# A change to a kernel

A Trainium2 kernel in raw Bass for eight cores. Each change is traced through the code before it is run; then its result is given, and at the end why.

## The inputs

From the reference program:

~~~python
D_MODEL = 1024
BATCH = 8
SEQ = 2048
DEPTH = 1
MIX_WIDTH = D_MODEL
CONV_WIDTH = MIX_WIDTH // 2
CONV_K = 3
RET_WIDTH = MIX_WIDTH - CONV_WIDTH
RET_HEADS = 4
RET_HEAD_DIM = RET_WIDTH // RET_HEADS
RET_CHUNK = 128
ROPE_BASE = 10000.0
N_IN_COLS = 3 * CONV_WIDTH + 4 * RET_WIDTH
D_FF = -(-8 * D_MODEL // (3 * 256)) * 256
DN_ALPHA = float((2 * DEPTH) ** 0.25)
DN_BETA = float((8 * DEPTH) ** -0.25)
LN_EPS = 1e-5
N_MOD = 6
def setup_inputs(seed: int = 0) -> dict:
    key = jax.random.key(seed)
    ks = jax.random.split(key, 16)
    d = D_MODEL
    f32 = jnp.float32
    x = jax.random.normal(ks[0], (BATCH, SEQ, d), f32)
    c = jax.random.normal(ks[1], (BATCH, d), f32)
    ada_w = jax.random.normal(ks[2], (DEPTH, d, N_MOD * d), f32) * d ** -0.5
    ada_b = jax.random.normal(ks[3], (DEPTH, N_MOD * d), f32) * 0.01
    w_in = jax.random.normal(ks[4], (DEPTH, d, N_IN_COLS), f32) * d ** -0.5
    v_lo = 3 * CONV_WIDTH + 2 * RET_WIDTH
    w_in = w_in.at[:, :, v_lo:v_lo + RET_WIDTH].multiply(DN_BETA)
    conv_w = jax.random.normal(ks[5], (DEPTH, CONV_K, CONV_WIDTH), f32) * CONV_K ** -0.5
    w_out = jax.random.normal(ks[6], (DEPTH, MIX_WIDTH, d), f32) * MIX_WIDTH ** -0.5 * DN_BETA
    ln1_g = 1.0 + 0.01 * jax.random.normal(ks[7], (DEPTH, d), f32)
    ln1_b = 0.01 * jax.random.normal(ks[8], (DEPTH, d), f32)
    w_gate = jax.random.normal(ks[9], (DEPTH, d, D_FF), f32) * d ** -0.5
    w_up = jax.random.normal(ks[10], (DEPTH, d, D_FF), f32) * d ** -0.5
    w_down = jax.random.normal(ks[11], (DEPTH, D_FF, d), f32) * D_FF ** -0.5 * DN_BETA
    ln2_g = 1.0 + 0.01 * jax.random.normal(ks[12], (DEPTH, d), f32)
    ln2_b = 0.01 * jax.random.normal(ks[13], (DEPTH, d), f32)
    return {"x": x, "c": c, "ada_w": ada_w, "ada_b": ada_b, "w_in": w_in,
            "conv_w": conv_w, "w_out": w_out, "ln1_g": ln1_g, "ln1_b": ln1_b,
            "w_gate": w_gate, "w_up": w_up, "w_down": w_down,
            "ln2_g": ln2_g, "ln2_b": ln2_b}
~~~

## The kernel

This version passes the check below. Parts that the changes do not touch are left out, as marked.

~~~python
import contextlib
import numpy as np
import ml_dtypes
import concourse.bass as bass
import concourse.mybir as mybir
from concourse.bass_utils import run_bass_kernel_spmd
F32 = mybir.dt.float32
BF16 = mybir.dt.bfloat16
U8 = mybir.dt.uint8
AF = mybir.ActivationFunctionType
ALU = mybir.AluOpType
D = 1024
# ... lines 13 to 17 left out
LN_EPS = 1e-5
HD = 128
L = 128
VEC_COL = {0: 0, 1: 4, 2: 8, 3: 12, 6: 16, 7: 20, 8: 24, 9: 28}
ADA_FIRST = [2, 3, 0, 1]
ADA_LATER = [4, 5, 6, 7, 8, 9, 10, 11]
class Arena:
    def __init__(self, nc, nbytes):
        self.t = nc.alloc_sbuf_tensor("arena", [128, nbytes], U8).ap()
        self.off = 0
        self.nbytes = nbytes
    def alloc(self, shape_free, dtype, at=None):
        n = int(np.prod(shape_free)) * {F32: 4, BF16: 2, U8: 1}[dtype]
        if at is None:
            at = self.off
            self.off += (n + 63) // 64 * 64
        assert at + n <= self.nbytes, ("arena overflow", at, n, self.nbytes)
        ap = self.t[:, at:at + n].bitcast(dtype)
        if len(shape_free) > 1:
            names = " ".join("d%d" % i for i in range(len(shape_free)))
            ap = ap.rearrange("p (%s) -> p %s" % (names, names), **{"d%d" % i: int(v) for i, v in enumerate(shape_free)})
        return ap
def fillers():
    F = {n: [] for n in range(18)}
    def x(n, tb, lo, hi):
        F[n] += [("x", 8 * tb + dc) for dc in range(lo, hi)]
    def conv(n, tb, cc):
# ... lines 45 to 76 stand in the diff
    F[16] += [("h2", g) for g in range(8)]
    out(16, 8)
    F[17] += [("h2", g) for g in range(8, 16)]
    out(17, 9)
    return F
# ... lines 82 to 128 left out
def build(S):
    NT = S // 128
    NB = S // 512
    assert S == 2048
    nc = bass.Bass("TRN2", target_bir_lowering=False)
    def din(name, shape, dt=F32):
        return nc.dram_tensor(name, list(shape), dt, kind="ExternalInput").ap()
# ... lines 136 to 139 left out
    adabg_d = din("ada_bg", [2, D])
# ... lines 141 to 147 left out
    wg_d = din("w_gate", [D, DFF])
    wu_d = din("w_up", [D, DFF])
    wd_d = din("w_down", [DFF, D])
    ln2g_d = din("ln2_g", [1, D])
    ln2b_d = din("ln2_b", [1, D])
# ... lines 153 to 160 stand in the diff
    wg_v = wg_d.rearrange("(kc p) n -> p kc n", p=128)
    wu_v = wu_d.rearrange("(kc p) n -> p kc n", p=128)
    A = Arena(nc, 207 * 1024)
    def ln_bufs():
        return [dict(bn6=A.alloc([2, 6], F32), mv=A.alloc([2], F32), ve=A.alloc([1], F32),
                     rstd=A.alloc([1], F32), nmr=A.alloc([1], F32)) for i in range(2)]
# ... lines 167 to 173 stand in the diff
    sc_bf = A.alloc([8], BF16)
    sc_bc = A.alloc([8, 128], BF16)
    mhalf = A.alloc([4], F32)
    abT = A.alloc([48], F32)
# ... lines 178 to 180 left out
    G_m = A.alloc([D], F32)
    G_f = A.alloc([D], F32)
# ... lines 183 to 188 left out
    Cs = A.alloc([512], F32, at=LN0 + 4096)
    yv = A.alloc([512], F32, at=LN0 + 6144)
    wout = A.alloc([8, D], BF16)
    Y0 = A.off
# ... lines 193 to 196 left out
    win = A.alloc([7, 8, 512], BF16)
# ... lines 198 to 200 left out
    hT = [A.alloc([8, 512], BF16) for i in range(2)]
    xt = [A.alloc([D], F32, at=H0 + 4096 * i) for i in range(2)]
    wst3 = xt
    sgate = [A.alloc([512], F32, at=H0 + 8192 + 2048 * i) for i in range(4)]
    G0 = A.off
# ... lines 206 to 221 stand in the diff
    U16 = A.alloc([4, 128], BF16)
    bn6 = A.alloc([4, 6], F32)
    mv = A.alloc([4, 2], F32)
    ve = A.alloc([4], F32)
    rstd = A.alloc([4], F32)
    nmr = A.alloc([4], F32)
    K1 = A.off
    R = [A.alloc([D], F32, at=W0 + 4096 * n if n < 14 else K0 + 4096 * (n - 14)) for n in range(NT)]
    h2T = [A.alloc([8, 512], BF16, at=X0 + 8192 * i if i < 2 else K0 + 8192 * (i - 1)) for i in range(NB)]
# ... lines 231 to 240 stand in the diff
        "d_c d_abT d_idf d_idb d_lnT d_gates d_mask d_x d_rope d_wst d_ln "
        "d_xt0 d_xt1 d_wgu0 d_wgu1 d_wgu2 d_wgu3 d_out0 d_out1 d_wd0 d_wd1 "
# ... lines 243 to 251 stand in the diff
        d_ada = [s["d_ada%d" % i] for i in range(4)]
        d_win = [s["d_win%d" % i] for i in range(7)]
        d_xt = [s["d_xt%d" % i] for i in range(2)]
        d_wgu = [s["d_wgu%d" % i] for i in range(NW)]
        d_wd = [s["d_wd%d" % i] for i in range(2)]
        d_out = [s["d_out%d" % i] for i in range(2)]
        block = st.enter_context(nc.Block())
        FILL = fillers()
        ITEMS = [it for n in range(NT + 2) for it in FILL[n]]
        POS = {it: i for i, it in enumerate(ITEMS)}
# ... lines 262 to 273 left out
        def _(e):
            def mod_columns(slot, bk, col):
                for j in range(4):
                    for kc in range(8):
                        ins = e.matmul(ps[bk][:, col + j:col + j + 1], lhsT=adab[slot][:, kc, j * 128:(j + 1) * 128],
                                       rhs=sc_bf[:, kc:kc + 1], start=(kc == 0), stop=(kc == 7))
                ins.then_inc(s["pe_ada"], 1)
            def x_group(dc, bk):
                for t in range(4):
                    ins = e.transpose(ps[bk][:, t * 128:(t + 1) * 128], xblk[:, t, dc * 128:(dc + 1) * 128], identf)
                ins.then_inc(s["pe_x"], 1)
            def proj_conv(j, i, bk):
                tb, cc = divmod(i, 4)
                for kc in range(8):
# ... lines 288 to 299 stand in the diff
            for dc in range(7):
                x_group(dc, dc + 1)
            e.wait_ge(s["act_sc"], 1)
            for i, blk in enumerate(ADA_FIRST):
                e.wait_ge(d_ada[i], 16)
                mod_columns(i, 0, VEC_COL[blk])
            e.wait_ge(s["dve_mod"], 2)
            x_group(7, 0)
            e.wait_ge(s["act_h"], 4)
            e.wait_ge(s["dve_h"], 4)
            e.wait_ge(d_win[0], 16)
            for cc in range(4):
                proj_conv(0, cc, cc).then_inc(s["pe_c1"], 1)
            e.wait_ge(d_win[1], 16)
            for cc in range(4):
                proj_conv(1, cc, 4 + cc).then_inc(s["pe_c2"], 1)
            e.wait_ge(d_win[2], 16)
# ... lines 317 to 322 stand in the diff
                    e.wait_ge(s["act_h"], it[1] - 3)
                if it[0] == "c1":
                    e.wait_ge(s["act_cs"], it[1] + 1)
                if it[0] == "c2":
                    e.wait_ge(s["dve_u"], it[1] + 1)
                if it[0] == "c3":
                    e.wait_ge(s["dve_yc"], it[1] + 1)
# ... lines 330 to 335 left out
            def out_half(m, half, bk):
                tb, t = divmod(m, 4)
                for kc in range(8):
                    ins = e.matmul(ps[bk], lhsT=yT[:, tb, kc, t * 128:(t + 1) * 128], rhs=wout[:, kc, half * 512:(half + 1) * 512],
                                   start=(kc == 0), stop=(kc == 7))
                ins.then_inc(s["pe_out"], 1)
            def h2_group(g, bk):
                tb, dc = divmod(g, 8)
                for t in range(4):
                    ins = e.transpose(ps[bk][:, t * 128:(t + 1) * 128], R[tb * 4 + t][:, dc * 128:(dc + 1) * 128], identf)
                ins.then_inc(s["pe_h2"], 1)
            def fill(it):
                bk = ring(it)
                ring_free(POS[it])
                if it[0] == "x":
                    e.wait_ge(s["d_x"], 64 * (it[1] // 8 + 1))
# ... lines 352 to 364 stand in the diff
                    proj_conv(0, it[1], bk).then_inc(s["pe_c1"], 1)
                elif it[0] == "c2":
                    proj_conv(1, it[1], bk).then_inc(s["pe_c2"], 1)
                elif it[0] == "c3":
                    proj_conv(2, it[1], bk).then_inc(s["pe_c3"], 1)
                elif it[0] == "out":
                    e.wait_ge(s["pl_wout"], 8)
                    e.wait_ge(s["dve_yc"], 4 * (it[1] // 4 + 1))
                    e.wait_ge(s["act_yT"], it[1] + 1)
                    out_half(it[1], it[2], bk)
# ... lines 375 to 424 stand in the diff
                    ins.then_inc(s["pe_T"], 1)
# ... lines 426 to 431 stand in the diff
                    for h in range(4):
                        o = ps[6][:, h * 128:(h + 1) * 128]
                        ins = e.matmul(o, lhsT=Pm[:, h, :], rhs=v_[:, h * 128:(h + 1) * 128], start=True, stop=(n == 1))
                        if n > 1:
                            ins = e.matmul(o, lhsT=qkT[:, h, :], rhs=U16[:, h, :], start=False, stop=True)
                    ins.then_inc(s["pe_r"], 1)
            def gate_up(k):
# ... lines 439 to 447 left out
                for gu in range(2):
                    for kc in range(8):
                        ins = e.matmul(ps[pb + gu], lhsT=wgu[w][:, gu, kc, :], rhs=h2T[b][:, kc, :], start=(kc == 0), stop=(kc == 7))
# ... lines 451 to 490 left out
        def _(e):
# ... lines 492 to 494 left out
            def h_evac(g, bk):
                tb, dc = divmod(g, 8)
                e.wait_ge(s["pe_x"], g + 1)
                e.activation(out=hT[tb % 2][:, dc, :], in_=ps[bk], func=AF.Identity,
                             bias=modT[:, dc:dc + 1], scale=modT[:, 8 + dc:9 + dc]).then_inc(s["act_h"], 1)
            e.wait_ge(s["dve_mod"], 2)
            for dc in range(4):
                h_evac(dc, dc + 1)
# ... lines 503 to 508 stand in the diff
                e.activation(out=R[m], in_=R[m], func=AF.Identity, bias=B["nmr"][:, 0:1],
                             scale=B["rstd"][:, 0:1]).then_inc(s["act_x1"], 1)
            def h2_evac(g, bk):
                tb, dc = divmod(g, 8)
                e.wait_ge(s["pe_h2"], g + 1)
                e.activation(out=h2T[tb][:, dc, :], in_=ps[bk], func=AF.Identity,
                             bias=mod2[:, 8 + dc:9 + dc], scale=mod2[:, dc:dc + 1]).then_inc(s["act_h2"], 1)
            def fill(it):
                if it[0] == "x":
                    h_evac(it[1], ring(it))
                elif it[0] == "c1":
                    e.wait_ge(s["pe_c1"], it[1] + 1)
                    e.wait_ge(s["dve_u"], it[1])
                    e.activation(out=Cs, in_=ps[ring(it)], func=AF.Copy).then_inc(s["act_cs"], 1)
                elif it[0] == "out" and it[2] == 1 and it[1] > 0:
                    x1_norm(it[1] - 1)
                elif it[0] == "h2":
# ... lines 526 to 547 stand in the diff
                    tb, t = divmod(n - 2, 4)
                    e.wait_ge(s["pe_try"], n - 1)
                    e.activation(out=yT[:, tb, 4:8, t * 128:(t + 1) * 128],
# ... lines 551 to 558 stand in the diff
                e.wait_ge(s["pe_gu"], 2 * k + 1)
                if k >= 4:
                    e.wait_ge(s["dve_a"], k - 3)
                e.activation(out=sgate[k % 4], in_=ps[2 * (k % 2)], func=AF.Silu).then_inc(s["act_si"], 1)
            def x2_norm(n):
                B = l2[n % 2]
# ... lines 565 to 567 left out
                e.activation(out=xn3[n % 2], in_=R[n], func=AF.Identity, bias=B["nmr"][:, 0:1],
                             scale=B["rstd"][:, 0:1]).then_inc(s["act_x2"], 1)
# ... lines 570 to 583 left out
        def _(e):
# ... lines 585 to 595 left out
            e.tensor_tensor(out=modT[:, 0:8], in0=ps[0][:, 0:8], in1=abT[:, 0:8], op=ALU.add).then_inc(s["dve_mod"], 1)
# ... lines 597 to 609 left out
                e.tensor_tensor(out=u[:, 2:514], in0=ps[bk], in1=C, op=ALU.mult).then_inc(s["dve_u"], 1)
# ... lines 611 to 613 left out
                e.tensor_scalar(out=y, in0=u[:, 2:514], scalar1=convw[:, cc, 2:3], scalar2=None, op0=ALU.mult).then_inc(s["dve_yv"], 1)
# ... lines 615 to 621 left out
            def conv_out(i, bk, y):
                tb, cc = divmod(i, 4)
                e.wait_ge(s["pe_c3"], i + 1)
                e.wait_ge(s["dve_yv"], 3 * i + 3)
                e.tensor_tensor(out=yT[:, tb, cc, :], in0=ps[bk], in1=y, op=ALU.mult).then_inc(s["dve_yc"], 1)
            e.wait_ge(s["d_mask"], 48)
            e.wait_ge(s["dve_z"], 2)
            for cc in range(4):
                conv_u(cc, 4 + cc, Cs4[cc], ub4[cc])
# ... lines 631 to 636 stand in the diff
                ins.then_inc(bn, 1)
                e.wait_ge(bn, n + 1)
                e.bn_aggr(out=B["mv"], in_=B["bn6"].rearrange("p a b -> p (a b)")).then_inc(mvs, 1)
            def shift_row(n, B, rstds, done):
                e.wait_ge(rstds, n + 1)
                e.scalar_tensor_tensor(out=B["nmr"], in0=B["mv"][:, 0:1], scalar=-1.0, in1=B["rstd"], op0=ALU.mult,
                                       op1=ALU.mult).then_inc(done, 1)
            def residual(m, half, bk):
                hs = slice(half * 512, (half + 1) * 512)
# ... lines 646 to 655 left out
            def fill(it):
                if it[0] == "ada":
                    j, blk = it[1], ADA_LATER[it[1]]
                    e.wait_ge(s["pe_ada"], 4 + j + 1)
                    if blk in VEC_COL:
                        mod_add(blk, ps[ring(it)][:, 0:4], s["dve_ada"])
                    else:
                        G, half = (G_m, blk - 4) if blk < 6 else (G_f, blk - 10)
                        if j == 0:
                            e.wait_ge(s["d_gates"], 32)
                        hs = slice(half * 512, (half + 1) * 512)
                        e.tensor_tensor(out=G[:, hs], in0=ps[ring(it)], in1=G[:, hs], op=ALU.add).then_inc(s["dve_ada"], 1)
                    if j == 5:
                        e.wait_ge(s["dve_ada"], 6)
                        e.wait_ge(s["d_lnT"], 32)
                        e.tensor_tensor(out=mod2[:, 0:8], in0=lnT[:, 0:8], in1=modT[:, 24:32], op=ALU.mult)
                        e.tensor_tensor(out=mod2[:, 8:16], in0=lnT[:, 8:16], in1=modT[:, 24:32], op=ALU.mult).then_inc(s["dve_m2"], 1)
                        e.wait_ge(s["dve_m2"], 1)
                        e.tensor_tensor(out=mod2[:, 8:16], in0=mod2[:, 8:16], in1=modT[:, 16:24], op=ALU.add).then_inc(s["dve_m2"], 1)
                elif it[0] == "c2":
                    i = it[1]
                    e.wait_ge(s["dve_yv"], 3 * i)
                    e.tensor_copy(out=ubuf[:, 0:2], in_=halo[:, i % 4, :])
                    conv_u(i, ring(it), Cs, ubuf)
                    e.wait_ge(s["dve_yc"], i)
                    conv_taps(i, ubuf, yv)
                elif it[0] == "c3":
                    conv_out(it[1], ring(it), yv)
                elif it[0] == "out":
# ... lines 685 to 711 stand in the diff
                                    in1=maskT.unsqueeze(1).to_broadcast([128, 4, 128]), op=ALU.mult).then_inc(s["dve_pm"], 1)
                for it in FILL[n][:-1]:
                    fill(it)
                if 1 <= n < NT:
                    e.wait_ge(s["pe_T"], n)
# ... lines 717 to 724 stand in the diff
                    e.wait_ge(s["pe_r"], n)
                    for h in range(4):
                        ins = e.bn_stats(out=bn6[:, h, :], in_=ps[6][:, h * 128:(h + 1) * 128])
                    ins.then_inc(s["dve_bn"], 1)
                    e.wait_ge(s["dve_bn"], n)
                    for h in range(4):
                        ins = e.bn_aggr(out=mv[:, h, :], in_=bn6[:, h, :])
# ... lines 732 to 785 left out
        def _(e):
            def ada_load(slot, blk):
                e.dma_start(out=adab[slot], in_=adaw_v[:, :, blk * 512:(blk + 1) * 512]).then_inc(d_ada[slot], 16)
            for i, blk in enumerate(ADA_FIRST):
                ada_load(i, blk)
# ... lines 791 to 800 stand in the diff
                    e.wait_ge(normed, n - 1)
                e.tensor_scalar(out=B["ve"], in0=B["mv"][:, 1:2], scalar1=LN_EPS, scalar2=None, op0=ALU.add).then_inc(ves, 1)
                e.wait_ge(ves, n + 1)
                e.tensor_tensor(out=B["rstd"], in0=B["ve"], in1=mhalf[:, 0:1], op=ALU.pow).then_inc(rstds, 1)
            def wgu_load(i):
                gi, fi = LOADS[i]
                fc = FF_GROUPS[gi][0] + fi
                if i == NW - 1:
                    e.wait_ge(s["act_yT"], NT)
                if i >= NW:
# ... lines 811 to 836 stand in the diff
                for it in FILL[n]:
                    if it[0] == "out" and it[2] == 1:
                        rstd_row(it[1], l1[it[1] % 2], s["dve_mv1"], s["pl_ve1"], s["pl_rstd1"], s["act_x1"])
# ... lines 840 to 847 left out
                e.tensor_tensor(out=wd_s[:, fc - FF_GROUPS[gi][0], :], in0=wst3[fc % 2], in1=G_f, op=ALU.mult).then_inc(s["pl_wd"], 1)
            def affine_x2(n):
                e.wait_ge(s["dve_lng2"], n + 1)
                e.tensor_tensor(out=xn3[n % 2], in0=xn3[n % 2], in1=lnb, op=ALU.add).then_inc(s["pl_lnb2"], 1)
# ... lines 852 to 868 left out
        def _(e):
            def x_load(tb):
                for t in range(4):
                    n = tb * 4 + t
                    e.dma_start(out=xblk[:, t, :], in_=x_d[n * 128:(n + 1) * 128, :]).then_inc(s["d_x"], 16)
# ... lines 874 to 876 left out
                e.dma_start(out=xt[m % 2], in_=x_d[m * 128:(m + 1) * 128, :]).then_inc(d_xt[m % 2], 16)
            e.dma_start(out=c_s, in_=c_d).then_inc(s["d_c"], 16)
            e.dma_start(out=identf, in_=identf_d).then_inc(s["d_idf"], 16)
# ... lines 880 to 911 stand in the diff
                    e.wait_ge(s["pl_wout"], 8)
                    e.wait_ge(s["dve_yc"], NT)
                    e.dma_start(out=lng, in_=ln1g_d.partition_broadcast(128)[:, 0, :]).then_inc(s["d_ln"], 16)
                    e.dma_start(out=lnb, in_=ln1b_d.partition_broadcast(128)[:, 0, :]).then_inc(s["d_ln"], 16)
# ... lines 916 to 935 left out
def _constants(S):
    NT = S // 128
    ident_f = np.eye(128, dtype=np.float32)
    ident_b = np.eye(128, dtype=np.float32).astype(ml_dtypes.bfloat16)
    j = np.arange(128)[:, None]
    i = np.arange(128)[None, :]
    maskT = (i >= j).astype(np.float32)
# ... lines 943 to 968 stand in the diff
    cst = _constants(S)
    f = lambda a: np.ascontiguousarray(np.asarray(a, dtype=np.float32))
    shared = dict(
        ada_w=f(ada_w[0]), ada_bT=f(np.asarray(ada_b[0]).reshape(48, 128).T),
        ada_bg=f(np.stack([np.asarray(ada_b[0])[2048:3072], np.asarray(ada_b[0])[5120:6144]], axis=0)),
# ... lines 974 to 986 left out
def kernel(x, c, ada_w, ada_b, w_in, conv_w, w_out, ln1_g, ln1_b, w_gate, w_up, w_down, ln2_g, ln2_b):
    x = np.asarray(x)
    B, S, _ = x.shape
    in_maps = make_in_maps(S, x, c, ada_w, ada_b, w_in, conv_w, w_out, ln1_g, ln1_b, w_gate, w_up, w_down, ln2_g, ln2_b)
    if S not in _NC_CACHE:
# ... lines 992 to 995 left out
~~~

## The check

Each version is built for the chip and then run in the instruction-level simulator with its race detector on. The run must end, and the outputs must be finite and agree with the reference within bounds. A version can fail by a data race, a semaphore race, a deadlock, NaN or inf, wrong values, a read of memory that it has not written, or a refusal by the build. The simulator fills memory that was never written with NaN and refuses most reads of bytes that still belong to an earlier tile.

## Change 1, to the kernel above

~~~diff
--- before.py
+++ after.py
@@ -45,32 +45,16 @@
         F[n] += [("c1", 4 * tb + cc), ("c2", 4 * tb + cc), ("c3", 4 * tb + cc)]
     def out(n, m):
         F[n] += [("out", m, 0), ("out", m, 1)]
-    x(1, 1, 0, 4)
-    F[1].append(("ada", 0))
-    x(2, 1, 4, 8)
-    F[2].append(("ada", 1))
-    conv(2, 1, 0)
-    conv(3, 1, 1)
-    F[3].append(("ada", 2))
-    conv(3, 1, 2)
-    conv(3, 1, 3)
-    x(4, 2, 0, 4)
-    F[4].append(("ada", 3))
-    x(5, 2, 4, 8)
-    F[5].append(("ada", 4))
-    conv(6, 2, 0)
-    F[6].append(("ada", 5))
-    conv(6, 2, 1)
-    conv(7, 2, 2)
-    F[7].append(("ada", 6))
-    conv(7, 2, 3)
-    x(8, 3, 0, 4)
-    F[8].append(("ada", 7))
-    x(9, 3, 4, 8)
-    conv(10, 3, 0)
-    conv(10, 3, 1)
-    conv(11, 3, 2)
-    conv(11, 3, 3)
+    for n in range(1, 12):
+        if n in (2, 3, 4, 5):
+            x(n, 2, (0, 2, 5, 6)[n - 2], (2, 5, 6, 8)[n - 2])
+        if n in (8, 9):
+            x(n, 3, 4 * (n - 8), 4 * (n - 7))
+        first, last = (n + 3, n + 4) if n < 10 else (13, 15) if n == 10 else (15, 16)
+        for i in range(first, last):
+            conv(n, i // 4, i % 4)
+        if n <= 8:
+            F[n].insert(1, ("ada", n - 1))
     for n in range(12, 16):
         out(n, 2 * (n - 12))
         out(n, 2 * (n - 12) + 1)
@@ -153,8 +137,8 @@
     identf_d = din("ident_f", [128, 128])
     identb_d = din("ident_b", [128, 128], BF16)
     maskT_d = din("maskT", [128, 128])
-    gL4_d = din("gL4", [128, 4])
-    rope_d = din("rope", [NT, 128, 1536])
+    dec_d = din("dec", [128, 12])
+    rope_d = din("rope", [NB, 128, 768])
     out_d = nc.dram_tensor("out", [S, D], F32, kind="ExternalOutput").ap()
     adaw_v = adaw_d.rearrange("(kc p) n -> p kc n", p=128)
     win_v = win_d.rearrange("(kc p) n -> p kc n", p=128)
@@ -167,7 +151,8 @@
     identf = A.alloc([128], F32)
     identb = A.alloc([128], BF16)
     maskT = A.alloc([128], F32)
-    gL4 = A.alloc([4], F32)
+    dec = A.alloc([12], F32)
+    gL4, vdec, eps4 = dec[:, 0:4], dec[:, 4:8], dec[:, 8:12]
     convw = A.alloc([4, 3], F32)
     halo = A.alloc([4, 2], F32)
     c_s = A.alloc([8], F32)
@@ -206,16 +191,14 @@
     wgu = [A.alloc([2, 8, 128], BF16) for i in range(3)]
     K0 = A.off
     ubuf = A.alloc([514], F32)
-    rope = A.alloc([1536], F32)
+    rope = [A.alloc([4, 192], F32) for i in range(2)]
     v_tm = [A.alloc([512], BF16) for i in range(2)]
     sg = [A.alloc([512], F32) for i in range(2)]
-    SG1 = A.off - 2048
     rA = [A.alloc([4, 2, 64], F32) for i in range(2)]
     rB = [A.alloc([4, 2, 64], F32) for i in range(2)]
     qk_tm = [A.alloc([1024], BF16) for i in range(2)]
     qkT = A.alloc([8, 128], BF16)
     Pm = A.alloc([4, 128], BF16)
-    RN0 = A.off
     rn = A.alloc([4, 128], F32)
     yret = A.alloc([512], BF16)
     U32 = A.alloc([4, 128], F32)
@@ -231,10 +214,13 @@
     xn3 = [A.alloc([D], F32, at=K0 + 24576 + 4096 * i) for i in range(2)]
     wgu.append(A.alloc([2, 8, 128], BF16, at=K0 + 32768))
     NW = 4
-    adab = [A.alloc([8, 512], BF16, at=at) for at in (G0, Y0 + 24576, Y0 + 8192, Y0 + 16384)]
-    Cs4 = [A.alloc([512], F32, at=Y0 + 8192 + 2048 * i) for i in range(3)] + [Cs]
-    yv4 = [A.alloc([512], F32, at=Y0 + 8192 + 6144 + 2048 * i) for i in range(3)] + [yv]
-    ub4 = [A.alloc([514], F32, at=at) for at in (Y0 + 20480, RN0, SG1)] + [ubuf]
+    adab = [A.alloc([8, 512], BF16, at=at) for at in (G0, Y0 + 8192, Y0 + 16384, Y0 + 24576)]
+    Cs4 = [A.alloc([512], F32, at=Y0 - 16384 + 2048 * i) for i in range(3)] + [Cs]
+    yv4 = [A.alloc([512], F32, at=Y0 - 10240 + 2048 * i) for i in range(3)] + [yv]
+    ub4 = [A.alloc([514], F32, at=at) for at in (Y0 - 4096, Y0 + 8192, Y0 + 8192 + 2112)] + [ubuf]
+    qk_t = [A.alloc([1024], BF16, at=Y0 + 16384 + 2048 * i) for i in range(4)] + [qk_tm[n % 2] for n in range(4, NT)]
+    v_t = [A.alloc([512], BF16, at=G0 + 8192 + 1024 * i) for i in range(4)] + [v_tm[n % 2] for n in range(4, NT)]
+    sg_t = [A.alloc([512], F32, at=Y0 + 24576 + 2048 * i) for i in range(4)] + [sg[n % 2] for n in range(4, NT)]
     ps = [nc.alloc_psum_tensor("ps%d" % i, [128, 512], F32).ap() for i in range(8)]
     psb = [p.bitcast(BF16) for p in ps]
     names = (
@@ -243,9 +229,9 @@
         "d_ada0 d_ada1 d_ada2 d_ada3 d_win0 d_win1 d_win2 d_win3 d_win4 d_win5 d_win6 "
         "pe_ada pe_x pe_qk pe_vg pe_c1 pe_c2 pe_c3 pe_trqk pe_S pe_r pe_T pe_try pe_out pe_h2 pe_gu pe_dn "
         "act_sc act_h act_v act_sg act_yT act_cs act_qkT act_u16 act_rn act_x1 act_h2 act_si act_x2 "
-        "dve_z dve_mod dve_h dve_ada dve_m2 dve_rb dve_nmr dve_yret dve_u dve_pm dve_yv dve_yc dve_bn dve_mv dve_u32a dve_u32 "
+        "dve_z dve_mod dve_h dve_ada dve_m2 dve_rb dve_nmr dve_u dve_pm dve_yv dve_yc dve_bn dve_mv dve_u32a "
         "dve_res dve_bn1 dve_mv1 dve_nmr1 dve_lng dve_lnb dve_a dve_dn dve_bn2 dve_mv2 dve_nmr2 dve_lng2 "
-        "pl_c pl_ve pl_rstd pl_qk pl_wout pl_ve1 pl_rstd1 pl_wd pl_ve2 pl_rstd2 pl_lnb2"
+        "pl_c pl_ve pl_rstd pl_qk pl_yret pl_u32 pl_wout pl_ve1 pl_rstd1 pl_wd pl_ve2 pl_rstd2 pl_lnb2"
     ).split()
     with contextlib.ExitStack() as st:
         s = {k: st.enter_context(nc.semaphore(k)) for k in names}
@@ -288,12 +274,18 @@
                     ins = e.matmul(ps[bk], lhsT=win[:, j, kc, cc * 128:(cc + 1) * 128], rhs=hT[tb % 2][:, kc, :],
                                    start=(kc == 0), stop=(kc == 7))
                 return ins
-            def proj_tok(n, j0):
+            def proj_tok(n, j0, done):
                 tb, t = divmod(n, 4)
                 for kc in range(8):
                     for j in (j0, j0 + 1):
                         ins = e.matmul(ps[j], lhsT=hT[tb % 2][:, kc, t * 128:(t + 1) * 128], rhs=win[:, 3 + j, kc, :],
                                        start=(kc == 0), stop=(kc == 7))
+                        if kc == 7:
+                            ins.then_inc(done, 1)
+            def proj_first(t, j, bk):
+                for kc in range(8):
+                    ins = e.matmul(ps[bk], lhsT=hT[0][:, kc, t * 128:(t + 1) * 128], rhs=win[:, 3 + j, kc, :],
+                                   start=(kc == 0), stop=(kc == 7))
                 return ins
             e.wait_ge(s["d_idf"], 16)
             e.wait_ge(s["d_x"], 64)
@@ -317,6 +309,29 @@
             for cc in range(4):
                 e.wait_ge(s["act_cs"], cc + 1)
                 proj_conv(2, cc, cc).then_inc(s["pe_c3"], 1)
+            e.wait_ge(d_win[3], 16)
+            for t in range(4):
+                e.wait_ge(s["dve_u"], t + 1)
+                proj_first(t, 0, 4 + t).then_inc(s["pe_qk"], 1)
+            e.wait_ge(d_win[4], 16)
+            for t in range(4):
+                e.wait_ge(s["dve_yc"], t + 1)
+                proj_first(t, 1, t).then_inc(s["pe_qk"], 1)
+            e.wait_ge(d_win[5], 16)
+            for t in range(4):
+                e.wait_ge(s["dve_rb"], t + 1)
+                proj_first(t, 2, 4 + t).then_inc(s["pe_vg"], 1)
+            e.wait_ge(d_win[6], 16)
+            for t in range(4):
+                e.wait_ge(s["dve_rb"], 4 + t + 1)
+                proj_first(t, 3, t).then_inc(s["pe_vg"], 1)
+            e.wait_ge(s["d_x"], 128)
+            for dc in range(8):
+                if dc < 4:
+                    e.wait_ge(s["act_v"], dc + 1)
+                else:
+                    e.wait_ge(s["act_sg"], dc - 3)
+                x_group(dc, (dc + 4) % 8)
             def ring_free(i):
                 it = ITEMS[i - 2] if i >= 2 else ("none",)
                 if it[0] == "x":
@@ -352,13 +367,13 @@
                     x_group(it[1] % 8, bk)
                 elif it[0] == "ada":
                     j, blk = it[1], ADA_LATER[it[1]]
-                    e.wait_ge(d_ada[j % 2], 16 * (j // 2 + 2))
+                    e.wait_ge(d_ada[0], 16 * (j + 2))
                     if blk in VEC_COL:
-                        mod_columns(j % 2, bk, 0)
+                        mod_columns(0, bk, 0)
                     else:
                         e.wait_ge(s["act_sc"], 2)
                         for kc in range(8):
-                            ins = e.matmul(ps[bk], lhsT=sc_bc[:, kc, :], rhs=adab[j % 2][:, kc, :], start=(kc == 0), stop=(kc == 7))
+                            ins = e.matmul(ps[bk], lhsT=sc_bc[:, kc, :], rhs=adab[0][:, kc, :], start=(kc == 0), stop=(kc == 7))
                         ins.then_inc(s["pe_ada"], 1)
                 elif it[0] == "c1":
                     e.wait_ge(s["act_h"], 8 * (it[1] // 4) + 4)
@@ -375,50 +390,43 @@
                 elif it[0] == "h2":
                     e.wait_ge(s["act_x1"], 4 * (it[1] // 8 + 1))
                     h2_group(it[1], bk)
-            for n in range(NT + 2):
-                if 1 <= n <= NT:
-                    e.wait_ge(s["pl_qk"], 2 * n)
+            for n in range(1, NT + 2):
+                if n <= NT:
+                    e.wait_ge(s["pl_qk"], 2 * n if n > 4 else 4 + n)
                     if n >= 2:
                         e.wait_ge(s["dve_u32a"], n - 1)
                     if n == 1:
                         e.wait_ge(s["d_idb"], 16)
+                        e.wait_ge(s["act_h"], 6)
                     for j in range(8):
-                        ins = e.transpose(psb[5][:, j * 128:(j + 1) * 128], qk_tm[(n - 1) % 2][:, j * 128:(j + 1) * 128], identb)
+                        ins = e.transpose(psb[5][:, j * 128:(j + 1) * 128], qk_t[n - 1][:, j * 128:(j + 1) * 128], identb)
                     ins.then_inc(s["pe_trqk"], 1)
-                if n < NT:
-                    if n == 0:
-                        e.wait_ge(s["dve_yc"], 2)
-                        e.wait_ge(d_win[3], 16)
-                        e.wait_ge(d_win[4], 16)
-                    else:
-                        e.wait_ge(s["act_h"], 8 * (n // 4) + 4)
-                        e.wait_ge(s["dve_rb"], 2 * n)
-                    proj_tok(n, 0).then_inc(s["pe_qk"], 1)
-                if 1 <= n <= NT:
+                if n < 4:
+                    fill(FILL[n][0])
+                elif n < NT:
+                    e.wait_ge(s["act_h"], 8 * (n // 4) + 4)
+                    e.wait_ge(s["dve_rb"], 2 * n)
+                    proj_tok(n, 0, s["pe_qk"])
+                if n <= NT:
                     e.wait_ge(s["act_qkT"], n)
                     for h in range(4):
                         ins = e.matmul(ps[5][:, h * 128:(h + 1) * 128], lhsT=qkT[:, 4 + h, :], rhs=qkT[:, h, :], start=True, stop=True)
                     ins.then_inc(s["pe_S"], 1)
-                if n < NT:
-                    if n == 0:
-                        e.wait_ge(s["dve_yc"], 4)
-                        e.wait_ge(d_win[5], 16)
-                        e.wait_ge(d_win[6], 16)
-                    else:
-                        e.wait_ge(s["act_sg"], n)
-                    proj_tok(n, 2).then_inc(s["pe_vg"], 1)
-                for it in FILL[n][:-1]:
+                if 4 <= n < NT:
+                    e.wait_ge(s["act_sg"], n)
+                    proj_tok(n, 2, s["pe_vg"])
+                for it in FILL[n][1 if n < 4 else 0:-1]:
                     fill(it)
                 if n >= 2:
-                    e.wait_ge(s["dve_yret"], n - 1)
+                    e.wait_ge(s["pl_yret"], n - 1)
                     for h in range(4):
                         ins = e.transpose(psb[6][:, h * 128:(h + 1) * 128], yret[:, h * 128:(h + 1) * 128], identb)
                     ins.then_inc(s["pe_try"], 1)
                 if 1 <= n <= NT:
                     e.wait_ge(s["dve_pm"], n)
                     e.wait_ge(s["act_v"], n)
-                k_, v_ = qk_tm[(n - 1) % 2], v_tm[(n - 1) % 2]
-                if 1 <= n < NT:
+                k_, v_ = qk_t[min(n, NT) - 1], v_t[min(n, NT) - 1]
+                if n < NT:
                     for h in range(4):
                         ins = e.matmul(ps[5][:, h * 128:(h + 1) * 128], lhsT=k_[:, 512 + h * 128:512 + (h + 1) * 128],
                                        rhs=v_[:, h * 128:(h + 1) * 128], start=True, stop=True)
@@ -426,6 +434,8 @@
                 for it in FILL[n][-1:]:
                     fill(it)
                 if 1 <= n <= NT:
+                    if n == 1:
+                        e.wait_ge(s["act_h"], 7)
                     if n >= 2:
                         e.wait_ge(s["act_yT"], n - 1)
                         e.wait_ge(s["act_u16"], n - 1)
@@ -503,6 +513,20 @@
             for cc in range(4):
                 e.wait_ge(s["pe_c1"], cc + 1)
                 e.activation(out=Cs4[cc], in_=ps[cc], func=AF.Copy).then_inc(s["act_cs"], 1)
+            def v_evac(n, bk):
+                for h in range(4):
+                    hs = slice(h * 128, (h + 1) * 128)
+                    ins = e.activation(out=v_t[n][:, hs], in_=ps[bk][:, hs], func=AF.Copy, scale=vdec[:, h:h + 1])
+                ins.then_inc(s["act_v"], 1)
+            e.wait_ge(s["d_mask"], 48)
+            for t in range(4):
+                e.wait_ge(s["pe_vg"], t + 1)
+                v_evac(t, 4 + t)
+            for t in range(4):
+                e.wait_ge(s["pe_vg"], 4 + t + 1)
+                e.activation(out=sg_t[t], in_=ps[t], func=AF.Silu).then_inc(s["act_sg"], 1)
+            for dc in range(8):
+                h_evac(8 + dc, (dc + 4) % 8)
             def x1_norm(m):
                 B = l1[m % 2]
                 e.wait_ge(s["dve_nmr1"], m + 1)
@@ -526,22 +550,23 @@
                     if it[1] == 0:
                         e.wait_ge(s["dve_m2"], 2)
                     h2_evac(it[1], ring(it))
-            for n in range(NT + 2):
-                if 1 <= n <= NT:
+            for n in range(1, NT + 2):
+                if n <= NT:
                     e.wait_ge(s["pe_trqk"], n)
                     e.activation(out=qkT.rearrange("p a b -> p (a b)"), in_=psb[5], func=AF.Copy).then_inc(s["act_qkT"], 1)
                 if n >= 2:
                     e.wait_ge(s["dve_nmr"], n - 1)
-                    e.wait_ge(s["dve_yret"], n - 2)
+                    e.wait_ge(s["pl_yret"], n - 2)
                     for h in range(4):
                         e.activation(out=rn[:, h, :], in_=ps[6][:, h * 128:(h + 1) * 128], func=AF.Identity,
                                      bias=nmr[:, h:h + 1], scale=rstd[:, h:h + 1]).then_inc(s["act_rn"], 1)
-                if n < NT:
-                    e.wait_ge(s["pe_vg"], n + 1)
-                    e.activation(out=v_tm[n % 2], in_=ps[2], func=AF.Copy).then_inc(s["act_v"], 1)
-                    if n >= 2:
-                        e.wait_ge(s["dve_yret"], n - 1)
-                    e.activation(out=sg[n % 2], in_=ps[3], func=AF.Silu).then_inc(s["act_sg"], 1)
+                if 4 <= n < NT:
+                    e.wait_ge(s["pe_vg"], 2 * n + 1)
+                    v_evac(n, 2)
+                    e.wait_ge(s["pe_vg"], 2 * n + 2)
+                    if n >= 6:
+                        e.wait_ge(s["pl_yret"], n - 1)
+                    e.activation(out=sg_t[n], in_=ps[3], func=AF.Silu).then_inc(s["act_sg"], 1)
                 for it in FILL[n][:-1]:
                     fill(it)
                 if n >= 2:
@@ -551,8 +576,8 @@
                                  in_=psb[6][:, 0:512].rearrange("p (h i) -> p h i", h=4), func=AF.Copy).then_inc(s["act_yT"], 1)
                 for it in FILL[n][-1:]:
                     fill(it)
-                if 1 <= n < NT:
-                    e.wait_ge(s["dve_u32"], n)
+                if n < NT:
+                    e.wait_ge(s["pl_u32"], n)
                     e.wait_ge(s["pe_r"], n)
                     e.activation(out=U16, in_=U32, func=AF.Copy).then_inc(s["act_u16"], 1)
             def silu(k):
@@ -631,6 +656,21 @@
                 conv_taps(cc, ub4[cc], yv4[cc])
             for cc in range(4):
                 conv_out(cc, cc, yv4[cc])
+            def rotate(r, n, bk):
+                tab = rope[(n // 4) % 2][:, n % 4, :]
+                src = ps[bk].rearrange("p (h t f) -> p h t f", h=4, t=2)
+                ctab = tab[:, 0:64].unsqueeze(1).unsqueeze(1).to_broadcast([128, 4, 2, 64])
+                stab = tab[:, 64:192].rearrange("p (t f) -> p t f", t=2).unsqueeze(1).to_broadcast([128, 4, 2, 64])
+                e.wait_ge(s["pe_qk"], r + 1)
+                e.wait_ge(s["d_rope"], 16 * (n // 4 + 1))
+                if r >= 2:
+                    e.wait_ge(s["pl_qk"], r - 1)
+                e.tensor_tensor(out=rA[r % 2], in0=src, in1=ctab, op=ALU.mult)
+                e.tensor_tensor(out=rB[r % 2], in0=src[:, :, ::-1, :], in1=stab, op=ALU.mult).then_inc(s["dve_rb"], 1)
+            for t in range(4):
+                rotate(t, t, 4 + t)
+            for t in range(4):
+                rotate(4 + t, t, t)
             def stats(src, B, bn, mvs, n):
                 for half in range(2):
                     ins = e.bn_stats(out=B["bn6"][:, half, :], in_=src[:, half * 512:(half + 1) * 512])
@@ -685,27 +725,14 @@
                     residual(it[1], it[2], ring(it))
                     if it[2] == 1:
                         row_stats1(it[1])
-            for n in range(NT + 2):
+            for n in range(1, NT + 2):
                 if n >= 2:
                     e.wait_ge(s["pl_rstd"], n - 1)
                     e.scalar_tensor_tensor(out=nmr, in0=mv[:, :, 0], scalar=-1.0, in1=rstd, op0=ALU.mult,
                                            op1=ALU.mult).then_inc(s["dve_nmr"], 1)
-                if n < NT:
-                    e.wait_ge(s["pe_qk"], n + 1)
-                    e.wait_ge(s["d_rope"], 16 * (n + 1))
-                    for qi, (c0, s0) in enumerate(((0, 256), (768, 1024))):
-                        src = ps[qi].rearrange("p (h t f) -> p h t f", h=4, t=2)
-                        ctab = rope[:, c0:c0 + 256].rearrange("p (h f) -> p h f", h=4).unsqueeze(2).to_broadcast([128, 4, 2, 64])
-                        stab = rope[:, s0:s0 + 512].rearrange("p (h t f) -> p h t f", h=4, t=2)
-                        if n > 0:
-                            e.wait_ge(s["pl_qk"], 2 * (n - 1) + qi + 1)
-                        e.tensor_tensor(out=rA[qi], in0=src, in1=ctab, op=ALU.mult)
-                        e.tensor_tensor(out=rB[qi], in0=src[:, :, ::-1, :], in1=stab, op=ALU.mult).then_inc(s["dve_rb"], 1)
-                if n >= 2:
-                    e.wait_ge(s["act_rn"], 4 * (n - 1))
-                    e.wait_ge(s["pe_try"], n - 2)
-                    e.tensor_tensor(out=yret, in0=rn.rearrange("p a b -> p (a b)"), in1=sg[n % 2],
-                                    op=ALU.mult).then_inc(s["dve_yret"], 1)
+                if 4 <= n < NT:
+                    rotate(2 * n, n, 0)
+                    rotate(2 * n + 1, n, 1)
                 if 1 <= n <= NT:
                     e.wait_ge(s["pe_S"], n)
                     e.tensor_tensor(out=Pm, in0=ps[5].rearrange("p (h i) -> p h i", h=4),
@@ -717,8 +744,6 @@
                     if n > 1:
                         e.wait_ge(s["act_u16"], n - 1)
                     e.tensor_tensor(out=U32, in0=ps[5].rearrange("p (h i) -> p h i", h=4), in1=U32, op=ALU.add).then_inc(s["dve_u32a"], 1)
-                    e.wait_ge(s["dve_u32a"], n)
-                    e.tensor_tensor(out=U32, in0=U32, in1=gL4.unsqueeze(2).to_broadcast([128, 4, 128]), op=ALU.mult).then_inc(s["dve_u32"], 1)
                 for it in FILL[n][-1:]:
                     fill(it)
                 if 1 <= n <= NT:
@@ -791,10 +816,17 @@
             for j in range(7):
                 e.dma_start(out=win[:, j, :, :], in_=win_v[:, :, j * 512:(j + 1) * 512]).then_inc(d_win[j], 16)
             e.memset(mhalf, -0.5).then_inc(s["pl_c"], 1)
-            for j in range(2):
-                e.wait_ge(s["pe_ada"], 4)
-                ada_load(j, ADA_LATER[j])
+            e.wait_ge(s["pe_ada"], 4)
+            ada_load(0, ADA_LATER[0])
             e.wait_ge(s["pl_c"], 1)
+            def qk_add(r, n, c0):
+                e.wait_ge(s["dve_rb"], r + 1)
+                e.tensor_tensor(out=qk_t[n][:, c0:c0 + 512], in0=rA[r % 2].rearrange("p a b c -> p (a b c)"),
+                                in1=rB[r % 2].rearrange("p a b c -> p (a b c)"), op=ALU.add).then_inc(s["pl_qk"], 1)
+            for t in range(4):
+                qk_add(t, t, 0)
+            for t in range(4):
+                qk_add(4 + t, t, 512)
             def rstd_row(n, B, mvs, ves, rstds, normed):
                 e.wait_ge(mvs, n + 1)
                 if n >= 2:
@@ -811,26 +843,31 @@
                     e.wait_ge(s["pe_gu"], 2 * (load_last[i - NW] + 1))
                 e.dma_start(out=wgu[i % NW][:, 0, :, :], in_=wg_v[:, :, fc * 128:(fc + 1) * 128]).then_inc(d_wgu[i % NW], 16)
                 e.dma_start(out=wgu[i % NW][:, 1, :, :], in_=wu_v[:, :, fc * 128:(fc + 1) * 128]).then_inc(d_wgu[i % NW], 16)
-            for n in range(NT + 2):
+            for n in range(1, NT + 2):
                 if n >= 2:
                     e.wait_ge(s["dve_mv"], n - 1)
-                    e.tensor_scalar(out=ve, in0=mv[:, :, 1], scalar1=LN_EPS, scalar2=None, op0=ALU.add).then_inc(s["pl_ve"], 1)
+                    e.tensor_tensor(out=ve, in0=mv[:, :, 1], in1=eps4, op=ALU.add).then_inc(s["pl_ve"], 1)
                     e.wait_ge(s["pl_ve"], n - 1)
                     e.wait_ge(s["act_rn"], 4 * (n - 2))
                     e.tensor_tensor(out=rstd, in0=ve, in1=mhalf, op=ALU.pow).then_inc(s["pl_rstd"], 1)
-                if n < NT:
-                    for qi in range(2):
-                        e.wait_ge(s["dve_rb"], 2 * n + qi + 1)
-                        e.tensor_tensor(out=qk_tm[n % 2][:, qi * 512:(qi + 1) * 512], in0=rA[qi].rearrange("p a b c -> p (a b c)"),
-                                        in1=rB[qi].rearrange("p a b c -> p (a b c)"), op=ALU.add).then_inc(s["pl_qk"], 1)
-                if 2 <= n < 8:
-                    e.wait_ge(s["pe_ada"], 4 + n - 1)
-                    ada_load(n % 2, ADA_LATER[n])
-                if 5 <= n < 13:
-                    kc = n - 5
+                    e.wait_ge(s["act_rn"], 4 * (n - 1))
+                    e.wait_ge(s["pe_try"], n - 2)
+                    e.tensor_tensor(out=yret, in0=rn.rearrange("p a b -> p (a b)"), in1=sg_t[n - 2],
+                                    op=ALU.mult).then_inc(s["pl_yret"], 1)
+                if 4 <= n < NT:
+                    qk_add(2 * n, n, 0)
+                    qk_add(2 * n + 1, n, 512)
+                if 4 <= n < 12:
+                    kc = n - 4
                     e.wait_ge(s["d_wst"], 16 * (kc + 1))
                     e.wait_ge(s["dve_ada"], 2)
                     e.tensor_tensor(out=wout[:, kc, :], in0=wstage, in1=G_m, op=ALU.mult).then_inc(s["pl_wout"], 1)
+                if n < NT:
+                    e.wait_ge(s["dve_u32a"], n)
+                    e.tensor_tensor(out=U32, in0=U32, in1=gL4.unsqueeze(2).to_broadcast([128, 4, 128]), op=ALU.mult).then_inc(s["pl_u32"], 1)
+                if n < 8:
+                    e.wait_ge(s["pe_ada"], 4 + n)
+                    ada_load(0, ADA_LATER[n])
                 if n == 13:
                     for i in range(NW - 1):
                         wgu_load(i)
@@ -880,32 +917,35 @@
             x_load(0)
             e.dma_start(out=abT, in_=adabT_d).then_inc(s["d_abT"], 16)
             e.dma_start(out=maskT, in_=maskT_d).then_inc(s["d_mask"], 16)
-            e.dma_start(out=gL4, in_=gL4_d).then_inc(s["d_mask"], 16)
+            e.dma_start(out=dec, in_=dec_d).then_inc(s["d_mask"], 16)
             e.dma_start(out=convw.rearrange("p a b -> p (a b)"), in_=convw_d).then_inc(s["d_mask"], 16)
             e.dma_start(out=identb, in_=identb_d).then_inc(s["d_idb"], 16)
-            e.dma_start(out=rope, in_=rope_d[0]).then_inc(s["d_rope"], 16)
+            e.dma_start(out=rope[0].rearrange("p a b -> p (a b)"), in_=rope_d[0]).then_inc(s["d_rope"], 16)
+            e.wait_ge(s["pe_x"], 8)
+            e.wait_ge(d_win[4], 16)
+            x_load(1)
+            e.dma_start(out=rope[1].rearrange("p a b -> p (a b)"), in_=rope_d[1]).then_inc(s["d_rope"], 16)
+            e.dma_start(out=G_m, in_=adabg_d[0:1, :].partition_broadcast(128)[:, 0, :]).then_inc(s["d_gates"], 16)
+            e.dma_start(out=G_f, in_=adabg_d[1:2, :].partition_broadcast(128)[:, 0, :]).then_inc(s["d_gates"], 16)
             e.dma_start(out=lnT[:, 0:8], in_=ln1gT_d).then_inc(s["d_lnT"], 16)
             e.dma_start(out=lnT[:, 8:16], in_=ln1bT_d).then_inc(s["d_lnT"], 16)
-            e.dma_start(out=G_m, in_=adabg_d[0:1, :].partition_broadcast(128)[:, 0, :]).then_inc(s["d_gates"], 16)
-            e.dma_start(out=G_f, in_=adabg_d[1:2, :].partition_broadcast(128)[:, 0, :]).then_inc(s["d_gates"], 16)
-            for n in range(NT):
-                if n == 0:
-                    e.wait_ge(s["pe_qk"], 1)
-                    x_load(1)
-                if n + 1 < NT:
-                    e.wait_ge(s["dve_rb"], 2 * n + 2)
-                    e.dma_start(out=rope, in_=rope_d[n + 1]).then_inc(s["d_rope"], 16)
-                if n == 2 or n == 5:
-                    tb = 2 if n == 2 else 3
-                    e.wait_ge(s["pe_x"], 8 * tb)
-                    x_load(tb)
-                if 4 <= n < 12:
-                    kc = n - 4
+            e.wait_ge(s["pe_x"], 16)
+            x_load(2)
+            e.wait_ge(s["dve_rb"], 8)
+            e.dma_start(out=rope[0].rearrange("p a b -> p (a b)"), in_=rope_d[2]).then_inc(s["d_rope"], 16)
+            for n in range(3, NT):
+                if 3 <= n < 11:
+                    kc = n - 3
                     e.wait_ge(s["pl_wout"], kc)
-                    e.wait_ge(s["dve_yc"], 4)
                     e.dma_start(out=wstage, in_=wout_d[kc * 128:(kc + 1) * 128, :]).then_inc(s["d_wst"], 16)
+                if n == 5:
+                    e.wait_ge(s["pe_x"], 24)
+                    x_load(3)
+                if n == 8:
+                    e.wait_ge(s["dve_rb"], 16)
+                    e.dma_start(out=rope[1].rearrange("p a b -> p (a b)"), in_=rope_d[3]).then_inc(s["d_rope"], 16)
                 if n == 11:
-                    e.wait_ge(s["pe_vg"], 12)
+                    e.wait_ge(s["pe_vg"], 24)
                     xt_load(0)
                     xt_load(1)
                 if n == 13:
@@ -943,26 +983,17 @@
     h = np.arange(4, dtype=np.float64)
     log_g = np.log1p(-(2.0 ** (-5.0 - h)))
     gL = np.exp(log_g * L)
-    gL4 = np.broadcast_to(gL[None, :], (128, 4)).astype(np.float32).copy()
     inv_freq = (10000.0 ** (-np.arange(0, HD, 2, dtype=np.float32) / np.float32(HD))).astype(np.float32)
     pos = np.arange(S, dtype=np.float32)
     ang = (pos[:, None] * inv_freq[None, :]).astype(np.float32)
     cos = np.cos(ang.astype(np.float64))
     sin = np.sin(ang.astype(np.float64))
-    ii = (np.arange(S) % L).astype(np.float64)
-    dq = np.exp(log_g[None, :] * ii[:, None])
-    dk = np.exp(-log_g[None, :] * ii[:, None]) * (HD ** -0.5)
-    rope = np.zeros((S, 1536), np.float64)
-    cq = dq[:, :, None] * cos[:, None, :]
-    sq = dq[:, :, None] * sin[:, None, :]
-    ck = dk[:, :, None] * cos[:, None, :]
-    sk = dk[:, :, None] * sin[:, None, :]
-    rope[:, 0:256] = cq.reshape(S, 256)
-    rope[:, 256:768] = np.stack([-sq, sq], axis=2).reshape(S, 512)
-    rope[:, 768:1024] = ck.reshape(S, 256)
-    rope[:, 1024:1536] = np.stack([-sk, sk], axis=2).reshape(S, 512)
-    rope = rope.astype(np.float32).reshape(NT, 128, 1536)
-    return dict(ident_f=ident_f, ident_b=ident_b, maskT=maskT, gL4=gL4, rope=rope)
+    rope = np.concatenate([cos, -sin, sin], axis=1).astype(np.float32)
+    rope = rope.reshape(NT // 4, 4, 128, 192).transpose(0, 2, 1, 3).reshape(NT // 4, 128, 768).copy()
+    pos_l = np.arange(L, dtype=np.float64)[:, None]
+    dec = np.concatenate([np.broadcast_to(gL[None, :], (L, 4)), np.exp(-log_g[None, :] * pos_l) * (HD ** -0.5),
+                          LN_EPS * np.exp(-2.0 * log_g[None, :] * pos_l)], axis=1).astype(np.float32)
+    return dict(ident_f=ident_f, ident_b=ident_b, maskT=maskT, dec=dec, rope=rope)
 _NC_CACHE = {}
 def make_in_maps(S, x, c, ada_w, ada_b, w_in, conv_w, w_out, ln1_g, ln1_b, w_gate, w_up, w_down, ln2_g, ln2_b):
     B = x.shape[0]
~~~

### Trace

1. The hunks, in order.
- `fillers`: conv groups 4..15 move to n=1..11, x blocks 2 and 3 to n=2..5 and 8..9, and ada j to n=j+1 at list place 1.
- Constants: `gL4` becomes `dec` [128,12]. `rope_d` becomes [NB,128,768], with two SBUF buffers of [4,192].
- Arena: `adab`, `Cs4`, `yv4` and `ub4` move. `qk_t`, `v_t` and `sg_t` are new views at Y0 and G0.
- Semaphores: `dve_yret` and `dve_u32` go; `pl_yret` and `pl_u32` come.
- PE: a prologue `proj_first` for tokens 0..3 and x block 1 over banks 0..7; ada uses slot 0 only; the loop starts at n=1.
- ACT: `v_evac` with scale `vdec`, and prologue evacuations.
- DVE: `rotate`. Pool: `qk_add`, `yret`, and the U32 scaling.
- Sync: new load order, with `d_rope` loads per block of four.
- Host tables: new `rope` and `dec`.

2. Fill lists by hand. n=1: c1 4, ada 0, c2 4, c3 4. n=2: x16, ada 1, x17, c1..c3 5. n=5: x22, ada 4, x23, c1..c3 8. n=10: conv 13 and 14; n=11: conv 15. Is block 2 whole at conv 8? Its c1 waits `act_h` >= 8*2+4 = 20. ACT made 4 in the first block (DVE made the other 4), so group g reaches g-3, and x23 gives 20. Exact.

3. Does x block 2 overwrite hT[0] under a reader? Its readers are the prologue `proj_conv` and `proj_first`, ahead of x16 on PE. The Trainium skill's TensorE page says MATMULs start and complete in program order, and `h_evac` waits `pe_x`. Block 3 enters hT[1] at n=8, after `proj_tok(7)` and conv 7. Closed.

4. Prologue banks. Columns j=0 go to banks 4..7 after `dve_u` t+1, and j=1 to banks 0..3 after `dve_yc` t+1. The v columns retake 4..7 after `dve_rb` 1..4, the gate columns 0..3 after 5..8. Then x groups use bank (dc+4)%8 after `act_v` or `act_sg`. At n=1, bank 5 waits `act_h` 6 (groups 8 and 9 out) and bank 6 waits 7. c1 4 waits 12, before any other bank is reused.

5. Rotation counts. `rotate(r)` waits `pl_qk` r-1, so `qk_add` r-2 has read rA[r%2]. PE at n<=4 waits `pl_qk` 4+n; `qk_add(4+t)` gives 5+t = 4+n for t=n-1. At n=5 it waits 10, after r=9. Right.

6. Aliases. wout is [8,1024] bf16, 16384 bytes ending at Y0, so Cs4, yv4 and ub4[0] lie inside it, the last ending at Y0-4096+2056. Pool writes wout from n=4 after `dve_ada` 2, which DVE posts after its prologue conv work. ub4[1] has 2056 bytes in a 2112-byte pitch. qk_t lies at Y0+16384..24576, where DVE's conv 8 writes in n=5 after `pe_T` 4. sg_t at Y0+24576 is last read by Pool at n=5, and block 3's c3 comes at n=9 behind PE's waits on `pl_yret`. v_t at G0+8192..12288 begins where adab[0] ends. The rope pair takes 2*3072 = 6144 bytes, the old 1536*4, so space does not grow.

7. Ada slot 0. First load 16, then ADA_LATER[0] after `pe_ada` 4 gives 32, and at loop n Pool waits `pe_ada` 4+n before load n. PE's ada j waits 16*(j+2). Each load is ordered behind a use of the earlier one. Could Pool block PE? At n=2 Pool needs `dve_u32a` 2 before the load of ada 2, and that add needs only ada 1. No cycle.

8. Retention values. q loses g^i, so the row shrinks by that factor; the normalisation cancels it if eps is multiplied by g^(-2i), and `dec` columns 8..11 hold that. The k decay moves to v through `vdec`, which ACT reads after `d_mask` 48. gL4 and eps4 on Pool follow DVE results, and DVE waited `d_mask` 48. The sums agree.

9. `d_rope`. The old loop issued rope n+1 only after `e.wait_ge(s["dve_rb"], 2 * n + 2)`, and those increments come after DVE's `d_rope` wait for table n. One load was in flight at a time.

10. Now Sync issues `rope_d[0]`, waits `pe_x` 8 and `d_win[4]` 16, then issues `rope_d[1]` with the same `.then_inc(s["d_rope"], 16)`. Do those waits prove the first table landed? `pe_x` counts transposes of x, `d_win[4]` a Pool weight load; neither follows `rope_d[0]`. DVE's first test, `e.wait_ge(s["d_rope"], 16 * (n // 4 + 1))` at n=0, asks for 16, and nothing makes it pass before `rope_d[1]` is issued.

11. Might one queue order them? The skill's DMA page says completion is not FIFO per issuing engine and that two DMAs in flight on one semaphore can fill each other's count. So 16 can be met by a mix of both loads, with rope[0] unfinished.

12. The later loads share `d_rope`. `rope_d[2]` waits `dve_rb` 8, which proves only `d_rope` >= 16; DVE at n=4 waits 32. `rope_d[3]` waits `dve_rb` 16, which proves 32, while n=8 waits 48. The d_x loads differ: `pe_x` 8, 16 and 24 each follow a `d_x` wait for the whole total.

13. Weighing: layout, banks, ring counts and arithmetic close. What stays open is `d_rope`, where the wait for 16 can be met by increments of a different load, on structure rather than timing. The read of a half-landed rope table would be its consequence. The forecast is a semaphore race at `d_rope`; a pass would need a checker that trusts the queue's order.

Verdict before the run: it fails with a semaphore race (chance of passing: 13 in 100).

### Result

The version failed with a semaphore race.

~~~text
SemaphoreRace: DVE (I-6007) waits for semaphore $108 d_rope >= 16, which can be met by SP (I-8256) (incremented it to 16) and also by SP (I-8263) (incremented it to 32): on hardware the wait may pass after either.
~~~

## Trying a fix

Steps 10 and 11 found it: DVE I-6007 waits d_rope >= 16, SP I-8256 and I-8263 are likely `rope_d[0]` and `rope_d[1]`. Each buffer needs its own semaphore, since its reload already follows its readers; the early prefetch stays.

~~~diff
--- before.py
+++ after.py
@@ -225,5 +225,5 @@
     psb = [p.bitcast(BF16) for p in ps]
     names = (
-        "d_c d_abT d_idf d_idb d_lnT d_gates d_mask d_x d_rope d_wst d_ln "
+        "d_c d_abT d_idf d_idb d_lnT d_gates d_mask d_x d_rope0 d_rope1 d_wst d_ln "
         "d_xt0 d_xt1 d_wgu0 d_wgu1 d_wgu2 d_wgu3 d_out0 d_out1 d_wd0 d_wd1 "
         "d_ada0 d_ada1 d_ada2 d_ada3 d_win0 d_win1 d_win2 d_win3 d_win4 d_win5 d_win6 "
@@ -663,5 +663,5 @@
                 stab = tab[:, 64:192].rearrange("p (t f) -> p t f", t=2).unsqueeze(1).to_broadcast([128, 4, 2, 64])
                 e.wait_ge(s["pe_qk"], r + 1)
-                e.wait_ge(s["d_rope"], 16 * (n // 4 + 1))
+                e.wait_ge(s["d_rope%d" % ((n // 4) % 2)], 16 * (n // 8 + 1))
                 if r >= 2:
                     e.wait_ge(s["pl_qk"], r - 1)
@@ -921,9 +921,9 @@
             e.dma_start(out=convw.rearrange("p a b -> p (a b)"), in_=convw_d).then_inc(s["d_mask"], 16)
             e.dma_start(out=identb, in_=identb_d).then_inc(s["d_idb"], 16)
-            e.dma_start(out=rope[0].rearrange("p a b -> p (a b)"), in_=rope_d[0]).then_inc(s["d_rope"], 16)
+            e.dma_start(out=rope[0].rearrange("p a b -> p (a b)"), in_=rope_d[0]).then_inc(s["d_rope0"], 16)
             e.wait_ge(s["pe_x"], 8)
             e.wait_ge(d_win[4], 16)
             x_load(1)
-            e.dma_start(out=rope[1].rearrange("p a b -> p (a b)"), in_=rope_d[1]).then_inc(s["d_rope"], 16)
+            e.dma_start(out=rope[1].rearrange("p a b -> p (a b)"), in_=rope_d[1]).then_inc(s["d_rope1"], 16)
             e.dma_start(out=G_m, in_=adabg_d[0:1, :].partition_broadcast(128)[:, 0, :]).then_inc(s["d_gates"], 16)
             e.dma_start(out=G_f, in_=adabg_d[1:2, :].partition_broadcast(128)[:, 0, :]).then_inc(s["d_gates"], 16)
@@ -933,5 +933,5 @@
             x_load(2)
             e.wait_ge(s["dve_rb"], 8)
-            e.dma_start(out=rope[0].rearrange("p a b -> p (a b)"), in_=rope_d[2]).then_inc(s["d_rope"], 16)
+            e.dma_start(out=rope[0].rearrange("p a b -> p (a b)"), in_=rope_d[2]).then_inc(s["d_rope0"], 16)
             for n in range(3, NT):
                 if 3 <= n < 11:
@@ -944,5 +944,5 @@
                 if n == 8:
                     e.wait_ge(s["dve_rb"], 16)
-                    e.dma_start(out=rope[1].rearrange("p a b -> p (a b)"), in_=rope_d[3]).then_inc(s["d_rope"], 16)
+                    e.dma_start(out=rope[1].rearrange("p a b -> p (a b)"), in_=rope_d[3]).then_inc(s["d_rope1"], 16)
                 if n == 11:
                     e.wait_ge(s["pe_vg"], 24)
~~~

Blocks 0 and 2 wait for 16 and 32 on `d_rope0`, blocks 1 and 3 for the same on `d_rope1`. `rope_d[2]` follows `dve_rb` 8 and `rope_d[3]` follows `dve_rb` 16, each behind the first wait on its own semaphore, so every count names one load. The cost is one more semaphore and no space. The main risk is a second fault that the first one hid, perhaps around the moved aliases and the left-out halo setup; a pass is the likelier outcome. Chance of passing: 77 in 100.

The patched version passed the check.

The run confirms that with one semaphore per buffer the race is gone and that no other fault shows in the simulator; the patched version was not run on a chip. It cures the fault: each wait now counts loads of one table buffer only. The early load of `rope_d[1]` stays, no engine gains a wait, and the cost is one more semaphore. The feared second fault in the aliases or the halo setup, partly a guess at left-out lines, did not show.

## Why change 1 failed

A wait shows that the DMAs it counts have completed only if every increment it does not count is ordered after the wait, or after the increments that it counts. Issue order gives neither: by the Trainium skill's DMA page, completion is not FIFO per issuing engine. Before the change, each next load waited for `dve_rb` 2n+2, behind DVE's use of the current table. A chip could be harmed: the page records stale data on trn2 from such sharing. That is not run for this kernel.

The trace in hindsight. The forecast was right, and by the real cause: steps 10 and 11 decided it, with step 9 giving the old protection. Step 12 names the later waits for 32 and 48, though the message names only the wait for 16; the patched version separates those loads too.

Step 8 is false in "the row shrinks by that factor". The old table multiplied q by g^i, at most 1, so dropping it makes the row grow by g^(-i). The variance then grows by g^(-2i), which is why eps is multiplied by that. Its conclusion stands.

Step 6 puts `Cs4` and `yv4` inside `wout`. That holds for the first three entries of each, while the fourth are `Cs` and `yv`, placed from `LN0`. Step 6 on the convolution's writes over `qk_t` rests on the left-out placement of `yT`. The patched version keeps those aliases, ring counts and ada waits, and the check found no fault in them.

To carry over. When a change lets a second DMA be issued earlier on a shared semaphore, check that its issue is ordered after some wait, on any engine, for the earlier DMA's full count. A wait on other loads or transposes serves where those themselves follow such a wait. Where every wait on the semaphore asks for the total of both DMAs, they may be in flight together.
